# A change to a kernel

A Trainium2 kernel in Tile. Each change is traced through the code before it is run; then its result is given, and at the end why.

## The inputs

From the reference program:

~~~python
D_MODEL = 2048
BATCH = 1
SEQ = 256
DEPTH = 2
DEC_BATCH = 8
DEC_SEQ = 4
PAST_LEN = 2048
PAGE_SIZE = 128
S5_WIDTH = D_MODEL // 2
CONV_WIDTH = D_MODEL - S5_WIDTH
S5_GROUP_CH = 16
S5_GROUPS = S5_WIDTH // S5_GROUP_CH
S5_STATE = 64
IN_COLS = S5_WIDTH + 2 * CONV_WIDTH
CONV_K = 31
D_FF = (11 * D_MODEL) // 4
FFN_K = 3
PE_DIM = 256
LN_EPS = 1e-5
DT_MIN = 1e-3
DT_MAX = 1e-1
ALPHA = (2.0 * DEPTH) ** 0.25
BETA = (8.0 * DEPTH) ** -0.25
kernel_name = "hymba_s5_conformer_convffn_deepnorm_step"
~~~

The reference program's inputs, by name, type and shape:

~~~text
x_prompt: float32 [1, 256, 2048]
x_sample: float32 [8, 4, 2048]
state_s5_re: float32 [2, 8, 64, 64]
state_s5_im: float32 [2, 8, 64, 64]
cache_conv: float32 [2, 8, 30, 1024]
cache_ffn_conv: float32 [2, 8, 2, 11264]
p_prompt: float32 [2, 1, 256, 256]
p_sample: float32 [2, 8, 4, 256]
w_in: float32 [2, 2048, 3072]
s5_lam_re: float32 [2, 64, 64]
s5_lam_im: float32 [2, 64, 64]
s5_log_dt: float32 [2, 64]
s5_b_re: float32 [2, 64, 64, 16]
s5_b_im: float32 [2, 64, 64, 16]
s5_c_re: float32 [2, 64, 16, 64]
s5_c_im: float32 [2, 64, 16, 64]
s5_d: float32 [2, 64, 16]
s5_w_glu: float32 [2, 1024, 1024]
conv_w: float32 [2, 31, 1024]
conv_b: float32 [2, 1024]
conv_ln_g: float32 [2, 1024]
conv_ln_b: float32 [2, 1024]
w_out: float32 [2, 2048, 2048]
ln1_g: float32 [2, 2048]
ln1_b: float32 [2, 2048]
ffn_w_up: float32 [2, 2048, 11264]
ffn_conv_w: float32 [2, 3, 11264]
ffn_conv_b: float32 [2, 11264]
ffn_w_down: float32 [2, 5632, 2048]
ln2_g: float32 [2, 2048]
ln2_b: float32 [2, 2048]
pe_w: float32 [2, 256, 2048]
pe_w_gate: float32 [2, 2048, 2048]
ln3_g: float32 [2, 2048]
ln3_b: float32 [2, 2048]
~~~

## The kernel

This version passes the check below. Parts that the changes do not touch are left out, as marked.

~~~python
from contextlib import ExitStack
import concourse.bass as bass
import concourse.tile as tile
from concourse import mybir
from concourse.masks import make_identity
F32 = mybir.dt.float32
F32R = mybir.dt.float32r
I32 = mybir.dt.int32
AF = mybir.ActivationFunctionType
OP = mybir.AluOpType
P = 128
DM = 2048
KD = DM // P
SEQ = 256
NB = 8
NT = 4
TOK = SEQ + NB * NT
DEPTH = 2
GROUPS = 64
ST = 64
CIN = 16
NPAIR = GROUPS // 2
S5C = 8
CVC = 8
CK = 31
FF = 44
FH = (15, 15, 14)
PEK = 2
EPS = 1e-5
ALPHA = (2.0 * DEPTH) ** 0.25
CW = 30 + SEQ + 1
CS = CK - 1 + NT + 1
CBW = CW + NB * CS
STW = CBW - 3
EW = 2 + SEQ + NB * 6
TG = TOK // 3
STEP = 4
NCH = TOK // STEP
UB = 8
SB = 8
SPLIT_AHEAD = 2
RAW_BUFS = 4
SUB_BUFS = 5
LO_BUFS = 4
RATE = (0.45, 0.45)
SETUP_RATE = 0.6
BANK = 1400.0
TICK = 2
U_LAG = 4000.0
BACK_LAG = 4000.0
LOAD_LAG = 4000.0
PS_LAG = 1500.0
PJ_LAG = 2500.0
W1 = 8
LOOK = 1
EV_GAP = 8
NATIVE = 8
U4_CUT = (4,12)
PRM = {}
_o = 0
for _n, _w in (("ln1_g", 16), ("ln1_b", 16), ("ln2_g", 16), ("ln2_b", 16),
               ("conv_b", 8), ("conv_ln_g", 8), ("conv_ln_b", 8), ("s5_d", 8),
               ("ffn_conv_w0", 88), ("ffn_conv_w1", 88), ("ffn_conv_w2", 88), ("ffn_conv_b", 88)):
    PRM[_n] = _o
    _o += _w
NPRM = _o
NMIX = PRM["ffn_conv_w0"]
EPARTS = ((0, 1, 2), (3, 4, 5, 6), (7,), (8, 9, 10), (11, 12, 13, 14), (15,))
def _order(mat, ms, ks, g):
    ms, ks = list(ms), list(ks)
    out = [(mat, k, m) for k in ks for m in ms[:g]]
    for m in ms[g:]:
        out += [(mat, k, m) for k in ks]
    return out
def layer_phases():
    ph = [("u0", _order("w_in", range(4), range(KD), 4))]
    for j in range(CVC):
        ph.append((f"p{j}", _order("w_in", [8 + j, 16 + j], range(KD), 0)))
        if j == 4:
            ph.append(("u1", _order("w_in", [4, 5], range(KD), 0)))
    ph.append(("u2", _order("w_in", [6], range(KD), 0)))
    ph.append(("u4", _order("w_in", [7], range(KD), 0)))
    ph.append(("oc", _order("w_out", range(KD), range(8, 16), 4)))
    ph.append(("g", _order("s5_w_glu", range(8), range(8), 4)))
    ph.append(("os", _order("w_out", range(KD), range(8), 4)))
    for z, ms in enumerate(EPARTS[:3]):
# ... lines 87 to 101 left out
PHASES = layer_phases()
NBLK = sum(len(b) for _, b in PHASES)
NUNIT = NBLK // UB
assert NUNIT * UB == NBLK
class Meter:
    def __init__(self, core, eng):
        self.core, self.eng = core, eng
    def __getattr__(self, name):
        f = getattr(self.eng, name)
        def call(out, *args, **kw):
            n = 1
            for d in out.shape[1:]:
                n *= d
            self.core.dve_t += 70.0 + n / 0.96
            return f(out, *args, **kw)
        return call
class Pair:
    def __init__(self, *t):
        self.t = t
    def __getitem__(self, ix):
        return self.t[ix[1]]
class Core:
    def __init__(self, tc, a, ctx):
        self.tc, self.nc, self.a, self.ctx = tc, tc.nc, a, ctx
        self.V = Meter(self, tc.nc.vector)
        self.pe_t = self.pe_l = self.dve_t = 0.0
        self.scan = None
        self.rate = SETUP_RATE
        self.bg = []
        self.late, self.timed = [], []
# ... lines 132 to 140 left out
    def stream_dma(self, upto):
        upto = min(upto, self.nblk // UB - 1)
        while self.next_dma <= upto:
            u = self.next_dma
            t = self.wp.tile([P, UB * P], F32, tag="wraw", name="wraw", bufs=RAW_BUFS)
            self.nc.sync.dma_start(t, self.a["wts"][u])
            self.raw[u] = t
            self.next_dma += 1
    def stream_hi(self, upto):
        upto = min(upto, self.nblk // SB - 1)
        while self.next_hi <= upto:
# ... lines 152 to 159 left out
            hi = self.wp.tile([P, SB * P], F32R, tag="whi", name="whi", bufs=SUB_BUFS)
# ... lines 161 to 163 left out
    def stream_lo(self, upto):
        upto = min(upto, self.nblk // SB - 1)
        while self.next_lo <= upto:
# ... lines 167 to 171 left out
            lo = self.wp.tile([P, SB * P], F32R, tag="wlo", name="wlo", bufs=LO_BUFS)
# ... lines 173 to 176 left out
    def next_block(self):
# ... lines 178 to 188 left out
        return [w[:, o * P:(o + 1) * P] for w in self.sub[s]]
    def start(self, gen, rate):
        b = [gen, rate, 0.0]
        self.bg.append(b)
        return b
    def defer(self, n, fn):
        self.late.append([n, fn])
    def at(self, ns, fn):
        self.timed.append((self.pe_t + ns, fn))
    def run_timed(self, force=False):
        for x in list(self.timed):
            if force or x[0] <= self.pe_t:
                self.timed.remove(x)
                x[1]()
    def flush(self):
        while self.late:
            self.late.pop(0)[1]()
    def tick(self):
        for x in self.late:
            x[0] -= 1
        while self.late and self.late[0][0] <= 0:
            self.late.pop(0)[1]()
        self.run_timed()
        if self.scan:
            self.scan[2] = min(self.scan[2] + self.rate * (self.pe_t - self.pe_l), BANK)
            while self.scan and self.scan[2] > 0 and self.step(self.scan):
                pass
        self.pe_l = self.pe_t
        for b in list(self.bg):
            if b is self.scan:
                continue
            b[2] = min(b[2] + b[1], 2 * b[1])
            while b[2] > 0 and self.step(b):
                pass
    def step(self, b):
# ... lines 224 to 226 left out
        except StopIteration:
            if b in self.bg:
                self.bg.remove(b)
            if b is self.scan:
                self.scan = None
            return False
        if cost is None:
            return False
        b[2] -= self.dve_t - t if b is self.scan else cost
        return True
    def finish(self, b):
        while b in self.bg:
            self.step(b)
            self.run_timed(True)
    def both(self, main, side):
        on = [main, side]
        while on:
            for g in list(on):
                try:
                    x = next(g)
                except StopIteration:
                    on.remove(g)
                    break
                if x is not None:
                    yield x
                    break
            else:
                yield None
    def pipeline(self, n, stages):
        last = max(d for d, _ in stages)
        for t in range(n + last):
            for d, f in stages:
                if 0 <= t - d < n:
                    f(t - d)
            if t >= last:
                yield
    def lazy(self, gen):
        self.lz, self.lz_n = gen, 0
    def need(self, k):
        while self.lz is not None and self.lz_n <= k + LOOK:
            try:
                next(self.lz)
                self.lz_n += 1
            except StopIteration:
                self.lz = None
    def acc_tile(self):
        while self.evq and self.evq[0][0] <= self.acc_n - 5:
            self.evict()
        self.acc_n += 1
        return self.ps.tile([P, 512], F32, tag="acc", name="acc", bufs=5)
    def evict(self):
        self.evq.pop(0)[1]()
        self.ev_pos = self.pos
    def sums(self, blocks):
        tot = {}
        for _, k, m in blocks:
            tot[m] = tot.get(m, 0) + 1
        return tot, {m: 0 for m in tot}, {}
    def run(self, blocks, xs, evac, sums=None, wide=False):
        nc = self.nc
        tot, seen, accs = sums or self.sums(blocks)
        for _, k, m in blocks:
            w = self.next_block()
            if m not in accs:
                if wide and len(accs) == 4:
                    accs[m] = (1 << 30, self.ps.tile([P, 512], F32, tag="one", name="acc5", bufs=1))
# ... lines 293 to 298 left out
            if len(w) == 1:
                self.pe_t += 485.0
                nc.tensor.matmul(out, w[0], self.x32[k], start=first, stop=last)
            else:
                xh, xl = xs(k)
                self.pe_t += 369.0
                nc.tensor.matmul(out, w[0], xh, start=first, stop=False)
                nc.tensor.matmul(out, w[0], xl, start=False, stop=False)
                nc.tensor.matmul(out, w[1], xh, start=False, stop=last)
            seen[m] += 1
            if last:
                a, t = accs.pop(m)
                self.evq.append((a, lambda m=m, t=t: evac(m, t[:, :TOK])))
            if self.evq and self.pos - self.ev_pos >= EV_GAP:
                self.evict()
        while self.evq:
            self.evict()
    def ln_begin(self, n):
        return {"n": n, "i": 0}
    def ln_tile(self, tag, bufs=1):
        return self.lp.tile([P, TOK], F32, tag=tag, name=tag, bufs=bufs)
    def ln_banks(self, st, n):
        if st["n"] != DM:
            return [self.acc_tile() for _ in range(n)]
        t = self.ps.tile([P, 2, 512], F32, tag="two", name="lnp", bufs=1)
        return [t[:, i] for i in range(n)]
    def ln_acc(self, st, v, last=False):
        nc = self.nc
        i = st["i"]
        st["i"] += 1
        if i == 0:
            def mean():
                cps = self.ln_banks(st, 1)[0]
                nc.tensor.matmul(cps[:, :TOK], self.ones_1, v, start=True, stop=True)
                st["c"], st["s1"], st["s2"] = self.ln_tile("ln_c"), self.ln_tile("ln_s1"), self.ln_tile("ln_s2")
                nc.scalar.activation(st["c"], cps[:, :TOK], AF.Copy, scale=1.0 / P)
                st["v0"] = v
            def first():
                self.V.tensor_tensor(v, v, st["c"], OP.subtract)
                nc.scalar.activation(st["s2"], v, AF.Square)
# ... lines 339 to 341 left out
        def shift():
            if not (last and st.get("pre")):
                self.V.tensor_tensor(v, v, st["c"], OP.subtract)
            st["q"] = self.ln_tile("ln_q", 1)
            nc.scalar.activation(st["q"], v, AF.Square)
        def add():
            if last:
                st["tail"] = (v, st["q"])
                return
            self.V.tensor_tensor(st["s1"], st["v0"] if i == 1 else st["s1"], v, OP.add)
            self.V.tensor_tensor(st["s2"], st["s2"], st["q"], OP.add)
        self.defer(1, shift)
        self.defer(2, add)
    def ln_pre(self, st, v, scale=1.0):
        def pre():
            st["pre"] = True
            self.V.scalar_tensor_tensor(v, v, scale, st["c"], op0=OP.mult, op1=OP.subtract)
        self.defer(3, pre)
    def ln_finish(self, st, fill=None, keep=False):
        nc = self.nc
        fill = fill or (lambda i: None)
        V = self.V
        full, col = self.ones_d, self.ones_d[:, 0:1]
# ... lines 365 to 368 left out
        for k, ss in enumerate(((st["s1"], st["s2"]), tail)):
# ... lines 370 to 373 left out
            if k == 0:
                fill(0)
        nc.tensor.matmul(b1[:, :TOK], full, st["s1"], start=True, stop=False)
        nc.tensor.matmul(b1[:, :TOK], full, tail[0], start=False, stop=True)
        fill(1)
        q, t, w = [self.lp.tile([TG, 3], F32, tag=f"ln_n{k}", name=f"ln_n{k}", bufs=1) for k in range(3)]
        e = self.lp.tile([TG, 6], F32, tag="ln_ne", name="ln_ne", bufs=1)
        yi = self.lp.tile([TG, 3], I32, tag="ln_ni", name="ln_ni", bufs=1)
# ... lines 382 to 396 left out
        dg = self.lp.tile([TG, 3, TG], F32, tag="ln_dg", name="ln_dg", bufs=1)
# ... lines 398 to 400 left out
        nc.tensor.matmul(b0[:, 8:8 + TOK], self.ones_1[:TG], dg.rearrange("p z t -> p (z t)"),
                         start=True, stop=True)
        st["md"], st["r"] = b1[:, :TOK], b0[:, 8:8 + TOK]
        if keep:
# ... lines 405 to 408 left out
    def ln_sub(self, st, v):
        nc = self.nc
        self.V.tensor_tensor(v, v, st["md"], OP.subtract)
    def ln_scale(self, st, v):
        t = self.ln_tile("ln_d", 2)
        self.V.tensor_tensor(t, v, st["r"], OP.mult)
        return t
    def split_hi(self, k, src, scale=1.0):
        self.nc.scalar.activation(self.xh[k], src, AF.Copy, scale=scale)
    def split_lo(self, k, src, scale=1.0):
        if scale == 1.0:
            self.V.tensor_tensor(self.xl[k], src, self.xh[k].bitcast(F32), OP.subtract)
        else:
            self.V.scalar_tensor_tensor(self.xl[k], src, scale, self.xh[k].bitcast(F32),
                                                op0=OP.mult, op1=OP.subtract)
    def split_x(self, k, src, scale=1.0):
        self.split_hi(k, src, scale)
        self.split_lo(k, src, scale)
    def xs(self, k):
        self.need(k)
        return self.xh[k], self.xl[k]
    def prm(self, name, i):
        if name in ("ln3_g", "ln3_b"):
            return self.ln3[:, self.layer, int(name == "ln3_b"), i:i + 1]
        o = PRM[name] + i
        if o >= NMIX:
            return self.parf[:, o - NMIX:o - NMIX + 1]
        return self.par[:, o:o + 1]
    def ln_layer(self, st, which, fill=None):
# ... lines 438 to 440 left out
        def norm(m):
            t = self.ln_scale(st, self.x32[m])
            g, b = gb[m]
            nc.scalar.activation(self.xh[m], t, AF.Identity, bias=b, scale=g)
            nc.scalar.activation(self.x32[m], t, AF.Identity, bias=b, scale=g)
        def low(m):
            self.V.tensor_tensor(self.xl[m], self.x32[m], self.xh[m].bitcast(F32), OP.subtract)
        self.lazy(self.pipeline(KD, ((0, lambda m: self.ln_sub(st, self.x32[m])), (1, norm), (3, low))))
        self.need(-LOOK)
        if fill:
            fill(2)
    def setup(self, mp):
        nc, a = self.nc, self.a
        C = DEPTH * NPAIR
        V = self.V
# ... lines 456 to 458 left out
        def tl(w=C):
            k = -(-w // C)
            while used[0] + k > room[0][1]:
                room.pop(0)
                used[0] = 0
            o = used[0] * C
            used[0] += k
            return room[0][0][:, o:o + w]
        par = tl(3 * C)
        nc.gpsimd.dma_start(par, a["s5par"])
        lr, li, ld = par[:, 0:C], par[:, C:2 * C], par[:, 2 * C:3 * C]
        dt, x1, th, em1, s1 = tl(), tl(), tl(), tl(), tl()
        MG = 12582912.0
        def exp_parts(x, y, n, r, acc, si):
            V.tensor_scalar(y, x, -87.0, 88.0, op0=OP.max, op1=OP.min)
            V.tensor_scalar(n, y, 1.4426950408889634, MG, op0=OP.mult, op1=OP.add)
            V.tensor_scalar(n, n, -MG, None, op0=OP.add)
            V.scalar_tensor_tensor(r, n, -0.693145751953125, y, op0=OP.mult, op1=OP.add)
            V.scalar_tensor_tensor(r, n, -1.4286068203094172e-06, r, op0=OP.mult, op1=OP.add)
            V.tensor_scalar(acc, r, 1.0 / 40320.0, None, op0=OP.mult)
            for f in (5040.0, 720.0, 120.0, 24.0, 6.0, 2.0, 1.0):
                V.scalar_tensor_tensor(acc, acc, 1.0 / f, r, op0=OP.add, op1=OP.mult)
            V.tensor_scalar(si.bitcast(I32), n, 127.0, 8388608.0, op0=OP.add, op1=OP.mult)
            return acc, si
# ... lines 483 to 491 left out
        thr = mp.tile([P, C], F32R, tag="yw", name="thr", bufs=1)
# ... lines 493 to 508 left out
        yield None
        nc.scalar.activation(sn, f, AF.Sin, scale=6.283185307179586)
        nc.scalar.activation(sh, f, AF.Sin, scale=3.141592653589793)
        yield None
        p, s = exp_parts(x1, *w)
# ... lines 514 to 547 left out
        def cmul(o, x, y, n):
            w = [u[:, :n] for u in u1]
            y = [v.rearrange("p (k c) -> p k c", k=1).to_broadcast([P, n, C]) for v in y]
            V.tensor_tensor(w[0], x[0], y[0], OP.mult)
            V.tensor_tensor(w[1], x[1], y[1], OP.mult)
            V.tensor_tensor(o[0], w[0], w[1], OP.subtract)
            V.tensor_tensor(w[0], x[0], y[1], OP.mult)
            V.tensor_tensor(w[1], x[1], y[0], OP.mult)
            V.tensor_tensor(o[1], w[0], w[1], OP.add)
# ... lines 557 to 564 left out
        tp = self.ps.tile([P, 512], F32, tag="one", name="tp", bufs=1)
        for s in range(4):
            for i in range(2):
                for g in range(2):
                    h = slice(g * ST, (g + 1) * ST)
                    lhs = self.q[h, i] if s == 3 else qs[i][h, 2 - s]
                    o = (2 * s + i) * ST
                    nc.tensor.matmul(tp[h, o:o + ST], lhs, self.ident[h, h], start=True, stop=True,
                                     tile_position=(g * ST, g * ST))
        self.pe_t += 1700.0
        yield from self.wait(1500.0)
        qt = tl(4 * P)
        V.tensor_copy(qt, tp)
        nc.gpsimd.dma_start(self.qd, qt)
    def wait(self, ns):
        t = self.pe_t + ns
        for _ in range(40):
            if self.pe_t >= t:
                return
            yield None
    def until(self, t):
        yield from self.wait(t - self.pe_t)
    def stack_tile(self, mp):
        return mp.tile([P, 4, STW], F32, tag="stack", name="stack", bufs=1)
    def s5(self, l, mp):
        nc, a = self.nc, self.a
        V, G = self.V, nc.gpsimd
        N4 = 4 * NCH
        def once(n, shp):
            return mp.tile(shp, F32, name=n, tag=n, bufs=1)
        fin = once("fin", [P, NPAIR, 2, 9])
        h0 = once("h0", [P, NPAIR, 2, NB])
        self.sm = {"e": once("em", [P, 4, 2, P]), "o": once("om", [P, 4, 2, P])}
        em, om = self.sm["e"], self.sm["o"]
        tm = once("tm", [P, 4, P])
        pw = once("pw", [P, 4, 2, 5, CIN])
        bs = once("bsm", [P, 4, 2, 2, CIN])
        kp = once("kp", [P, 7, 2, CIN])
        H = once("hin", [P, 2, 4, NCH])
        d0 = once("sd0", [P, 2, 4, NCH])
        nc.gpsimd.dma_start(h0, a["h0"][l])
        if l == 0:
            self.rate = SETUP_RATE
            yield from self.setup(mp)
        G.memset(om, 0.0)
        G.memset(bs, 0.0)
        G.memset(kp[:, 0:3], 0.0)
        G.memset(H[:, :, :, 0:1], 0.0)
        def cols(c):
            return slice(l * NPAIR + 4 * c, l * NPAIR + 4 * c + 4)
        def work(shp):
            n = 1
            for d in shp[1:]:
                n *= d
            t = mp.tile([P, 2 * N4], F32, tag="sw", name="sw", bufs=4)[:, :n]
            if len(shp) == 3:
                return t.rearrange("p (a b) -> p a b", b=shp[2])
            return t.rearrange("p (a b c) -> p a b c", b=shp[2], c=shp[3])
        def initial():
            hw = mp.tile([P, NPAIR, NB], F32, name="hw", tag="yw")
            shp = [P, NPAIR, NB]
            sl = slice(l * NPAIR, (l + 1) * NPAIR)
            ar, ai = [self.aP[:, i, 3, sl].rearrange("p (c o) -> p c o", o=1).to_broadcast(shp) for i in range(2)]
            fr, fi = fin[:, :, 0, 1:], fin[:, :, 1, 1:]
            G.tensor_tensor(fr, h0[:, :, 0], ar, OP.mult)
            G.tensor_tensor(hw, h0[:, :, 1], ai, OP.mult)
            G.tensor_tensor(fr, fr, hw, OP.subtract)
            G.tensor_tensor(fi, h0[:, :, 1], ar, OP.mult)
            G.tensor_tensor(hw, h0[:, :, 0], ai, OP.mult)
            G.tensor_tensor(fi, fi, hw, OP.add)
        def load_e(c, eng):
            bt = mp.tile([P, 4, 2, ST], F32, name="sbt", tag="sbt", bufs=1)
            eng.dma_start(bt, a["s5b"][l, c])
            qb = mp.tile([P, 4, 2, ST], F32, name="sqb", tag="sqb", bufs=1)
            for s in range(4):
                for g in range(2):
                    r0 = g * 2 * NPAIR + l * NPAIR + 4 * c
                    w = self.qd[r0:r0 + 4, s * P:(s + 1) * P]
                    src = bass.AP(tensor=w.tensor, offset=w.offset, ap=[[0, CIN], [4 * P, 4], [1, P]])
                    o = 32 * s + CIN * g
                    eng.dma_start(qb[o:o + CIN].rearrange("p q i s -> p q (i s)"), src)
            return bt, qb
        def load_o(c, eng):
            cc = mp.tile([P, 4, 2, CIN], F32, name="scc", tag="scc", bufs=1)
            eng.dma_start(cc, a["s5c"][l][:, 4 * c:4 * c + 4])
            bc = mp.tile([P, 4, 2, CIN], F32, name="sbc", tag="sbc", bufs=1)
            eng.dma_start(bc, a["s5bs"][l][:, 4 * c:4 * c + 4])
            return cc, bc
        def load_u(c):
            us = mp.tile([P, 4, NCH], F32, name="ust", tag="ust", bufs=2)
            d = self.u_d[c][0].rearrange("(q c) s n -> c q s n", q=4)
            for s in range(4):
                nc.sync.dma_start(us[32 * s:32 * s + 32], d[:, :, s])
            return us
        def make_e(bt, qb):
# ... lines 660 to 666 left out
            yield 1.0
            mf = m.rearrange("p q i s -> p (q i) s")
            ef = em.rearrange("p q i m -> p (q i) m")
            for g in range(2):
                nc.scalar.activation(ef[:, :, g * ST:(g + 1) * ST], mf, AF.Copy, scale=self.mask2[:, g:g + 1])
        def make_o(c, cc, bc):
            sl = cols(c)
            shp = [P, 4, 4, 2 * CIN]
            m1, m2 = work(shp), work(shp)
            cb = cc.rearrange("p q i o -> p q (i o)").rearrange("p q (k w) -> p q k w", k=1).to_broadcast(shp)
            ap = [self.aP[:, i, :, sl].rearrange("p k q -> p q k").rearrange("p q (k o) -> p q k o", o=1)
                  .to_broadcast(shp) for i in range(2)]
            V.tensor_tensor(m1, cb, ap[0], OP.mult)
            V.tensor_tensor(m2, cb, ap[1], OP.mult)
            yield 1.0
            V.tensor_tensor(pw[:, :, 0, 1:5], m1[:, :, :, :CIN], m2[:, :, :, CIN:], OP.subtract)
            V.scalar_tensor_tensor(pw[:, :, 1, 1:5], m1[:, :, :, CIN:], -1.0, m2[:, :, :, :CIN],
                                   op0=OP.mult, op1=OP.subtract)
            nc.scalar.activation(pw[:, :, 0, 0], cc[:, :, 0], AF.Copy)
            nc.scalar.activation(pw[:, :, 1, 0], cc[:, :, 1], AF.Copy, scale=-1.0)
            yield 1.0
            shp = [P, 4, 2 * CIN]
            s1, s2 = work(shp), work(shp)
            bb = bc.rearrange("p q i o -> p q (i o)")
            qq = [self.q[:, i, sl].rearrange("p (q o) -> p q o", o=1).to_broadcast(shp) for i in range(2)]
            V.tensor_tensor(s1, bb, qq[0], OP.mult)
            V.tensor_tensor(s2, bb, qq[1], OP.mult)
            for g in range(2):
                h = slice(g * ST, (g + 1) * ST)
                V.tensor_tensor(bs[h, :, 0, g], s1[h, :, :CIN], s2[h, :, CIN:], OP.subtract)
                V.tensor_tensor(bs[h, :, 1, g], s1[h, :, CIN:], s2[h, :, :CIN], OP.add)
            yield 1.0
            yield from self.wait(PJ_LAG)
            kps = self.ps.tile([P, 512], F32, tag="one", name="kps", bufs=1)
            self.pe_t += 400.0
            for i in range(2):
                for q in range(4):
                    nc.tensor.matmul(kps[32 * q:32 * q + 32, :4 * CIN], bs[:, q, i].rearrange("p g c -> p (g c)"),
                                     pw[:, q, i, 0:4].rearrange("p k o -> p (k o)"), start=(i == 0), stop=(i == 1),
                                     tile_position=(0, 32 * q))
            kv = kps[:, :4 * CIN].rearrange("p (k o) -> p k o", o=CIN)
            for g in range(2):
                nc.scalar.activation(kp[:, 3:7, g], kv, AF.Copy, scale=self.mask2[:, g:g + 1])
            yield None
            k0 = kp[:, 3].rearrange("p g o -> p (g o)")
            V.scalar_tensor_tensor(k0, self.eye, self.prm("s5_d", c), k0, op0=OP.mult, op1=OP.add)
            kd = self.dp.tile([P, 7 * 2 * CIN], F32, tag="k_d", name="k_d", bufs=2)
            G.dma_start(kd, kp.rearrange("p k g o -> p (k g o)"))
            while state["p"] < c - 1:
                yield None
            of = om.rearrange("p q i (r g o) -> p (q i) r g o", g=2, o=CIN)
            pf = pw.rearrange("p q i k o -> p (q i) k o")
            for g in range(2):
                h = slice(g * ST, (g + 1) * ST)
                nc.scalar.activation(of[h, :, :, g], pf[h, :, 1:5], AF.Copy)
            kw = kd.rearrange("(q c) w -> c q w", q=4)
            def back():
                for s in range(4):
                    nc.sync.dma_start(tm[32 * s:32 * s + 32], kw[:, :, (3 - s) * 32:(3 - s) * 32 + P])
                state["o"] = c
            self.at(BACK_LAG, back)
        def tables(c):
            tb = mp.tile([P, 2, N4], I32, tag="stb", name="stb", bufs=1)
            shp = [P, 4, NCH]
            f = self.fint[:, cols(c)].rearrange("p (q o) -> p q o", o=1).to_broadcast(shp)
            n = self.tix.rearrange("p (o n) -> p o n", o=1).to_broadcast(shp)
            tv = tb.rearrange("p k (q n) -> p k q n", n=NCH)
            G.tensor_tensor(tv[:, 1], n, f, OP.mult)
            G.tensor_tensor(tb[:, 0], tb[:, 1], self.quart.to_broadcast([P, N4]), OP.add)
            m = self.mag[:, cols(c)].rearrange("p (q o) -> p q o", o=1).to_broadcast(shp)
            k = self.keep.rearrange("p (o n) -> p o n", o=1).to_broadcast(shp)
            for i in range(2):
                G.tensor_tensor(d0[:, i], k, m, OP.mult)
            f = tb.bitcast(F32)
            nc.scalar.activation(f, tb, AF.Sin, scale=6.283185307179586 / 4294967296.0)
            return f
        def inject(us):
            v = self.ps.tile([P, 2, 512], F32, tag="two", name="bu", bufs=1)
            self.pe_t += 1100.0
            for q in range(4):
                for i in range(2):
                    nc.tensor.matmul(v[:, i, q * NCH:(q + 1) * NCH], em[:, q, i], us[:, q], start=True, stop=True)
            return v
        def scan(c, v, tb):
            G.tensor_copy(H[:, 0, :, SEQ // STEP:], h0[:, 4 * c:4 * c + 4, 0])
            G.tensor_copy(H[:, 1, :, SEQ // STEP:], h0[:, 4 * c:4 * c + 4, 1])
            shp = [P, 2, N4]
            cosb, sinb = [tb[:, k:k + 1].to_broadcast(shp) for k in range(2)]
            A, B = work(shp), work(shp)
            V.tensor_tensor(A, v[:, :, :N4], cosb, OP.mult)
            V.tensor_tensor(B, v[:, :, :N4], sinb, OP.mult)
            yield 1.0
            V.tensor_tensor(A[:, 0], A[:, 0], B[:, 1], OP.add)
            V.tensor_tensor(A[:, 1], A[:, 1], B[:, 0], OP.subtract)
            yield 1.0
            Af = A.rearrange("p r t -> p (r t)")
            V.tensor_tensor_scan(Af, d0.rearrange("p r q n -> p (r q n)"), Af, 0.0, OP.mult, OP.add)
            yield 1.0
            V.tensor_tensor(B, A, cosb, OP.mult)
            yield 1.0
            V.tensor_tensor(A, A, sinb, OP.mult)
            yield 1.0
            Av, Bv = [t.rearrange("p r (q n) -> p r q n", n=NCH) for t in (A, B)]
            e = SEQ // STEP
            V.tensor_tensor(H[:, 0, :, 1:e], Bv[:, 0, :, 0:e - 1], Av[:, 1, :, 0:e - 1], OP.subtract)
            V.tensor_tensor(H[:, 1, :, 1:e], Av[:, 0, :, 0:e - 1], Bv[:, 1, :, 0:e - 1], OP.add)
            yield 1.0
            def final():
                f = fin[:, 4 * c:4 * c + 4]
                G.tensor_tensor(f[:, :, 0, 0:1], Bv[:, 0, :, e - 1:e], Av[:, 1, :, e - 1:e], OP.subtract)
                G.tensor_tensor(f[:, :, 1, 0:1], Av[:, 0, :, e - 1:e], Bv[:, 1, :, e - 1:e], OP.add)
                for i in range(2):
                    G.tensor_tensor(f[:, :, i, 1:], f[:, :, i, 1:], Bv[:, i, :, e:], OP.add)
            return final
        def project(c, us):
            y = self.ps.tile([P, 512], F32, tag="one", name="y", bufs=1)
            self.pe_t += 1600.0
            for q in range(4):
                o = y[:, q * NCH:(q + 1) * NCH]
                nc.tensor.matmul(o, tm[:, q], us[:, q], start=True, stop=False)
                nc.tensor.matmul(o, om[:, q, 0], H[:, 0, q], start=False, stop=False)
                nc.tensor.matmul(o, om[:, q, 1], H[:, 1, q], start=False, stop=True)
            return y
        def gelu(c, y):
            y5 = mp.tile([P, N4], F32, tag="y5", name="y5", bufs=1)
            w = mp.tile([P, N4], F32, tag="yw", name="yw", bufs=1)
            nc.scalar.activation(w, y[:, :N4], AF.Square)
            nc.scalar.activation(y5, y[:, :N4], AF.Copy)
            nc.scalar.activation(w, w, AF.Identity, bias=1.0, scale=0.044715)
            yield from self.wait(1500.0)
            V.tensor_tensor(w, w, y5, OP.mult)
            nc.scalar.activation(w, w, AF.Tanh, scale=0.7978845608028654)
            yield from self.wait(1000.0)
            V.scalar_tensor_tensor(w, w, 1.0, y5, op0=OP.add, op1=OP.mult)
            d = self.dp.tile([P, 4, NCH], F32, tag="y_d", name="y_d", bufs=2)
            G.dma_start(d, w.rearrange("p (q n) -> p q n", n=NCH))
            dv = d.rearrange("(r c) q n -> c r q n", r=4)
            u = self.u32[c].rearrange("p (r n) -> p r n", r=4)
            def back():
                for q in range(4):
                    nc.sync.dma_start(u[32 * q:32 * q + 32], dv[:, :, q])
                self.gdone.append((c, self.pe_t + LOAD_LAG))
            self.at(BACK_LAG, back)
        state = {"i": -1, "p": -1, "e": -1, "o": -1}
        def prep():
            go = load_o(0, G)
            ge = load_e(0, G)
            if l == 0:
                yield from self.wait(4000.0)
            for c in range(S5C):
                while state["i"] < c - 1:
                    yield None
                yield from make_e(*ge)
                state["e"] = c
                if c + 1 < S5C:
                    self.at(2000.0, lambda: nxt.append(load_e(c + 1, nc.sync)))
                yield from make_o(c, *go)
                if c + 1 < S5C:
                    go = load_o(c + 1, nc.sync)
                    while not nxt:
                        yield None
                    ge = nxt.pop()
                    yield from self.wait(3000.0)
            self.rate = RATE[l]
        def main():
            us = {}
            initial()
            tb = tables(0)
            for c in range(S5C):
                if c not in us:
                    while c not in self.u_d:
                        yield None
                    yield from self.until(self.u_d[c][1])
                    us[c] = load_u(c)
                    yield from self.wait(LOAD_LAG)
                while state["e"] < c:
                    yield None
                self.rate = RATE[l]
                v = inject(us[c])
                state["i"] = c
                if c + 1 in self.u_d and self.u_d[c + 1][1] <= self.pe_t:
                    us[c + 1] = load_u(c + 1)
                yield from self.wait(PS_LAG)
                final = yield from scan(c, v, tb)
                if c + 1 < S5C:
                    tb = tables(c + 1)
                yield from self.wait(PJ_LAG)
                final()
                while state["o"] < c:
                    yield None
                y = project(c, us.pop(c))
                state["p"] = c
                yield from self.wait(PS_LAG)
                yield from gelu(c, y)
        nxt = []
        yield from self.both(main(), prep())
        nc.gpsimd.dma_start(a["fin"][l], fin)
    def mixer(self, l, ph):
        nc, a = self.nc, self.a
        V = self.V
        with self.tc.tile_pool(name="mx", bufs=1) as mp:
            self.u32 = [mp.tile([P, TOK], F32, name=f"u32_{c}", tag=f"u32_{c}") for c in range(S5C)]
            cvo = [mp.tile([P, TOK], F32, name=f"cvo_{c}", tag=f"cvo_{c}") for c in range(CVC)]
            self.u_d, self.gdone = {}, []
            scan = self.scan = self.start(self.s5(l, mp), 0.0)
            def ev_u(m, acc):
                t = mp.tile([P, STEP, NCH], F32, tag="cvt", name="ut", bufs=3)
                nc.scalar.activation(t, acc.rearrange("p (n s) -> p s n", s=STEP), AF.Copy)
                d = self.dp.tile([P, STEP, NCH], F32, tag=f"u_d{m}", name=f"u_d{m}", bufs=1)
                nc.gpsimd.dma_start(d, t)
                self.u_d[m] = (d, self.pe_t + U_LAG)
            self.run(ph["u0"], self.xs, ev_u)
            cst = self.ln_begin(CVC * P)
            stacks, cbuf = {}, {}
            def stack(j):
                cb = cbuf.pop(j)
                d = self.dp.tile([P, CBW], F32, tag="cb_d", name="cb_d", bufs=2)
                nc.gpsimd.dma_start(d, cb)
                cw = mp.tile([P, 4, 8, 32], F32, tag="cw", name="cw", bufs=1)
                nc.gpsimd.dma_start(cw, a["convw"][l, j])
                out = self.stack_tile(mp)
                for s in range(4):
                    nc.gpsimd.dma_start(out[32 * s:32 * s + 32], d[:, s:s + STW].rearrange("(b c) w -> c b w", b=4))
                nc.gpsimd.dma_start(a["convo"][l, j], cb)
                stacks[j] = (out, cw)
            def window(t, b, off):
                w = t[:, b, off:off + (NB - 1) * CS + NT]
                return bass.AP(tensor=w.tensor, offset=w.offset, ap=[list(w.ap[0]), [CS, NB], [1, NT]])
            def conv(j):
                st, cw = stacks.pop(j)
                o = self.acc_tile()
                for k in range(8):
                    self.tick()
                    self.pe_t += 640.0
                    for b in range(4):
                        nc.tensor.matmul(o[32 * b:32 * b + 32, :SEQ], cw[:, b, k], st[:, b, 4 * k:4 * k + SEQ],
                                         start=(k == 0), stop=False, tile_position=(0, 32 * b))
                    for b in range(4):
                        nc.tensor.matmul(o[32 * b:32 * b + 32, SEQ:TOK], cw[:, b, k], window(st, b, CW + 4 * k),
                                         start=False, stop=(k == 7), tile_position=(0, 32 * b))
                nc.scalar.activation(cvo[j], o[:, :TOK], AF.Identity, bias=self.prm("conv_b", j))
                self.ln_acc(cst, cvo[j], j == CVC - 1)
            for j in range(CVC):
                cb = mp.tile([P, CBW], F32, tag="cbuf", name="cbuf", bufs=1)
                nc.gpsimd.dma_start(cb, a["convi"][l, j])
                cbuf[j] = cb
                part = {}
                def ev(m, acc):
                    t = mp.tile([P, TOK], F32, tag="cvt", name="cvt", bufs=3)
# ... lines 916 to 921 left out
                    def glu():
                        V.scalar_tensor_tensor(cb[:, 30:30 + SEQ], t[:, :SEQ], 1.0, v[:, :SEQ],
                                               op0=OP.add, op1=OP.mult)
                        new = cb[:, CW:].rearrange("p (b t) -> p b t", t=CS)[:, :, CK - 1:CK - 1 + NT]
                        V.scalar_tensor_tensor(new, t[:, SEQ:].rearrange("p (b t) -> p b t", t=NT), 1.0,
                                               v[:, SEQ:].rearrange("p (b t) -> p b t", t=NT),
                                               op0=OP.add, op1=OP.mult)
# ... lines 929 to 940 left out
            def fill(z):
                if cut[z] < cut[z + 1]:
                    self.run(ph["u4"][cut[z]:cut[z + 1]], self.xs, ev_u, sums)
            fill(0)
            self.flush()
            self.ln_finish(cst, lambda z: z and fill(z), keep=True)
            th = {}
            def c_norm(j):
                t = self.ln_scale(cst, cvo[j])
                nc.scalar.activation(cvo[j], t, AF.Identity, bias=self.prm("conv_ln_b", j),
                                     scale=self.prm("conv_ln_g", j))
                nc.scalar.activation(t, cvo[j], AF.Tanh, scale=0.5)
                th[j] = t
            def c_silu(j):
                V.scalar_tensor_tensor(cvo[j], th.pop(j), 1.0, cvo[j], op0=OP.add, op1=OP.mult)
                self.split_hi(j, cvo[j], 0.5)
            self.lazy(self.pipeline(CVC, ((0, lambda j: self.ln_sub(cst, cvo[j])), (1, c_norm), (2, c_silu),
                                          (3, lambda j: self.split_lo(j, cvo[j], 0.5)))))
            def ev_oc(m, acc):
                V.scalar_tensor_tensor(self.x32[m], self.x32[m], ALPHA, acc, op0=OP.mult, op1=OP.add)
                if m >= 4:
                    split_g()
            def split_g(force=False):
                while self.gdone and (force or self.gdone[0][1] <= self.pe_t):
                    c = self.gdone.pop(0)[0]
                    self.split_x(8 + c, self.u32[c])
                    gsplit.add(c)
            def xs_g(k):
                split_g()
                while k not in gsplit:
                    self.step(scan)
                    self.run_timed(True)
                    split_g(True)
                return self.xs(8 + k)
            gsplit = set()
            self.need(-LOOK)
            fill(2)
            self.run(ph["oc"], lambda k: self.xs(k - 8), ev_oc)
            def ev_g(m, acc):
                t = mp.tile([P, TOK], F32, tag="cvt", name="gt", bufs=3)
                nc.scalar.activation(t, acc, AF.Tanh, scale=0.25)
                w = mp.tile([P, TOK], F32, tag="cvt", name="gt", bufs=3)
                V.scalar_tensor_tensor(w.rearrange("p (n s) -> p s n", s=STEP),
                                       t.rearrange("p (s n) -> p s n", s=STEP), 1.0,
                                       self.u32[m].rearrange("p (s n) -> p s n", s=STEP), op0=OP.add, op1=OP.mult)
                self.split_x(m, w, 0.25)
# ... lines 987 to 990 left out
            def ev_os(m, acc):
                V.tensor_tensor(self.x32[m], self.x32[m], acc, OP.add)
                self.ln_acc(st, self.x32[m], m == KD - 1)
                if m == 6:
                    self.ln_pre(st, self.x32[KD - 1])
            self.run(ph["os"], self.xs, ev_os)
        return st
    def load_p(self, l, mp):
        nc = self.nc
        self.phi = self.pp.tile([P, PEK, TOK], F32R, name="phi", tag="phi", bufs=1)
        self.plo = self.pp.tile([P, PEK, TOK], F32R, name="plo", tag="plo", bufs=1)
        p32 = mp.tile([P, PEK, TOK], F32, name="p32", tag="sw", bufs=4)
        nc.sync.dma_start(p32, self.a["pt"][l])
        nc.scalar.activation(self.phi, p32, AF.Copy)
        self.V.tensor_tensor(self.plo, p32, self.phi.bitcast(F32), OP.subtract)
    def embed_part(self, ph, z, e):
        self.run(ph[f"e{z}"], lambda k: (self.phi[:, k], self.plo[:, k]),
                 lambda m, acc: self.nc.scalar.activation(e[m % 8], acc, AF.Copy, scale=0.5))
    def ffn(self, l, ph, st, e8):
        nc, a = self.nc, self.a
        V = self.V
        with self.tc.tile_pool(name="ff", bufs=1) as fp:
            self.parf = fp.tile([P, NPRM - NMIX], F32, name="parf", tag="parf")
            nc.sync.dma_start(self.parf, a["prm"][l][:, NMIX:])
            NH = 2 * max(FH)
            ring = [fp.tile([P, EW], F32, name=f"fe{i}", tag=f"fe{i}") for i in range(3)]
            for t in ring:
                nc.gpsimd.memset(t[:, 0:2], 0.0)
            nh = max(FH)
            hh = [fp.tile([P, TOK], F32R, name=f"hh{i}", tag=f"hh{i}") for i in range(nh)]
            hl = [fp.tile([P, TOK], F32R, name=f"hl{i}", tag=f"hl{i}") for i in range(nh)]
            cnt = [0]
            half = {}
            def samp(t, o, n):
                return t[:, o:o + NB * 6].rearrange("p (b x) -> p b x", x=6)[:, :, :n]
            def ev_up(m, acc):
# ... lines 1027 to 1030 left out
                es = e[:, 2 + SEQ:].rearrange("p (b x) -> p b x", x=6)
                nc.gpsimd.tensor_copy(es[:, :, 0:2], cache[:, z])
                nc.scalar.activation(e[:, 2:2 + SEQ], acc[:, :SEQ], AF.Copy)
                nc.scalar.activation(es[:, :, 2:6], acc[:, SEQ:].rearrange("p (b t) -> p b t", t=NT), AF.Copy)
                o = fp.tile([P, EW], F32, tag="fo", name="fo", bufs=3)
# ... lines 1036 to 1040 left out
                V.scalar_tensor_tensor(o[:, :w], e[:, 0:EW - 2], self.prm("ffn_conv_w0", m), o[:, :w],
                                       op0=OP.mult, op1=OP.add)
                nc.gpsimd.tensor_copy(stage[:, z, :, 0], e[:, SEQ:EW:6])
                nc.gpsimd.tensor_copy(stage[:, z, :, 1], e[:, SEQ + 1:EW:6])
                if m < FF:
                    half[j] = o
                    return
                g = half.pop(j)
                th = fp.tile([P, EW], F32, tag="fth", name="fth", bufs=3)
# ... lines 1050 to 1057 left out
                V.scalar_tensor_tensor(hl[i], h, 0.5, hh[i].bitcast(F32), op0=OP.mult, op1=OP.subtract)
            self.ln_layer(st, 1, lambda z: self.embed_part(ph, z, e8))
            st = self.ln_begin(DM)
            def ev_d0(m, acc):
                V.scalar_tensor_tensor(self.x32[m], self.x32[m], ALPHA, acc, op0=OP.mult, op1=OP.add)
            def ev_dn(m, acc):
                V.tensor_tensor(self.x32[m], self.x32[m], acc, OP.add)
                if last:
                    self.ln_acc(st, self.x32[m], m == KD - 1)
                    if m == 6:
                        self.ln_pre(st, self.x32[KD - 1])
            j0 = 0
            for h, n in enumerate(FH):
                last = h == len(FH) - 1
                cache = fp.tile([P, NH, NB, 2], F32, name="fcache", tag="fcache")
                nc.sync.dma_start(cache[:, :2 * n], a["ffni"][l][:, j0:j0 + n].rearrange("p j g b t -> p (j g) b t"))
                stage = fp.tile([P, NH, 9, 2], F32, name="fstage", tag="fstage")
                self.run(ph[f"up{h}"], self.xs, ev_up, wide=True)
                nc.gpsimd.dma_start(a["ffno"][l][:, j0:j0 + n].rearrange("p j g b t -> p (j g) b t"), stage[:, :2 * n])
                self.run(ph[f"dn{h}"], lambda k: (hh[k - j0], hl[k - j0]), ev_d0 if h == 0 else ev_dn)
                j0 += n
        return st
    def samp4(self, t):
        w = t[:, SEQ + 2:SEQ + 2 + (NB - 1) * 6 + NT]
        return bass.AP(tensor=w.tensor, offset=w.offset, ap=[list(w.ap[0]), [6, NB], [1, NT]])
    def embed(self, l, ph, st, e8):
        nc, a = self.nc, self.a
        V = self.V
        with self.tc.tile_pool(name="pg", bufs=1) as ep:
            e = e8 + [ep.tile([P, TOK], F32, name=f"e{m}", tag=f"e{m}") for m in range(8, KD)]
            self.ln_layer(st, 2, lambda z: self.embed_part(ph, 3 + z, e[8:]))
            st3 = self.ln_begin(DM)
            def ev(m, acc):
                t = ep.tile([P, TOK], F32, tag="et", name="et", bufs=2)
                nc.scalar.activation(t, acc, AF.Tanh, scale=0.5)
                V.scalar_tensor_tensor(t, t, 1.0, e[m], op0=OP.add, op1=OP.mult)
                V.scalar_tensor_tensor(self.x32[m], self.x32[m], 1.0 if m == KD - 1 else ALPHA, t,
                                       op0=OP.mult, op1=OP.add)
                self.ln_acc(st3, self.x32[m], m == KD - 1)
                if m == 6:
                    self.ln_pre(st3, self.x32[KD - 1], ALPHA)
            self.run(ph["pg"], self.xs, ev, wide=True)
        if l + 1 < DEPTH:
            self.ln_layer(st3, 3)
            return
        self.ln_finish(st3)
        def out(m):
            t = self.ln_scale(st3, self.x32[m])
            nc.scalar.activation(self.x32[m], t, AF.Identity, bias=self.prm("ln3_b", m), scale=self.prm("ln3_g", m))
            nc.sync.dma_start(a["y"][m], self.x32[m])
        for _ in self.pipeline(KD, ((0, lambda m: self.ln_sub(st3, self.x32[m])), (1, out))):
            pass
    def build(self):
        nc, tc, a = self.nc, self.tc, self.a
        ctx = self.ctx
        self.pp = ctx.enter_context(tc.tile_pool(name="pp", bufs=1))
        self.wp = ctx.enter_context(tc.tile_pool(name="wp", bufs=1))
        self.lp = ctx.enter_context(tc.tile_pool(name="lp", bufs=1))
        self.ps = ctx.enter_context(tc.tile_pool(name="ps", bufs=1, space=bass.MemoryType.PSUM))
        self.dp = ctx.enter_context(tc.tile_pool(name="dp", bufs=1, space=bass.MemoryType.DRAM))
        pp = self.pp
        self.x32 = [pp.tile([P, TOK], F32, name=f"x32_{k}") for k in range(KD)]
        self.xh = [pp.tile([P, TOK], F32R, name=f"xh_{k}") for k in range(KD)]
        self.xl = [pp.tile([P, TOK], F32R, name=f"xl_{k}") for k in range(KD)]
        self.ones_d = pp.tile([P, P], F32, name="ones_d")
        self.ones_1 = pp.tile([P, P], F32, name="ones_1")
        self.ident = pp.tile([P, P], F32, name="ident")
        self.quart = pp.tile([P, 1], I32, name="quart")
        self.tix = pp.tile([P, NCH], I32, name="tix")
        self.keep = pp.tile([P, NCH], F32, name="keep")
        self.eye = pp.tile([P, 32], F32, name="eye")
        for k in range(KD):
            nc.sync.dma_start(self.x32[k], a["xt"][k])
            if k % 2 and k < 2 * RAW_BUFS:
                self.stream_dma(k // 2)
        nc.vector.memset(self.ones_d, 1.0 / DM)
        nc.vector.memset(self.ones_1, 1.0)
        warm = self.lp.tile([P, 1], F32, tag="warm", name="warm", bufs=1)
        nc.scalar.activation(warm, self.ones_1[:, 0:1], AF.Silu)
        make_identity(nc, self.ident)
        nc.gpsimd.memset(self.quart, 1 << 30)
        e = SEQ // STEP
        nc.gpsimd.iota(self.tix[:, :e], pattern=[[STEP, e]], base=0, channel_multiplier=0)
        nc.gpsimd.memset(self.tix[:, e:], 0)
        nc.gpsimd.memset(self.keep, 0.0)
        nc.gpsimd.memset(self.keep[:, 1:e], 1.0)
        nc.gpsimd.tensor_tensor(self.eye, self.ident[:, 0:32], self.ident[:, 32:64], OP.add)
        for k in (64, 96):
            nc.gpsimd.tensor_tensor(self.eye, self.eye, self.ident[:, k:k + 32], OP.add)
        self.lazy(self.pipeline(KD, ((0, lambda k: self.split_hi(k, self.x32[k])),
                                     (1, lambda k: self.split_lo(k, self.x32[k])))))
        self.ln3 = pp.tile([P, DEPTH, 2, KD], F32, name="ln3")
        nc.sync.dma_start(self.ln3, a["ln3"])
        self.mask2 = pp.tile([P, 2], F32, name="mask2")
        nc.sync.dma_start(self.mask2, a["mask2"])
        C = DEPTH * NPAIR
        self.mag = pp.tile([P, C], F32, name="mag")
        self.aP = pp.tile([P, 2, 4, C], F32, name="aP")
        self.q = pp.tile([P, 2, C], F32, name="q")
        self.fint = pp.tile([P, C], I32, name="fint")
        self.qd = self.dp.tile([P, 4 * P], F32, name="q_d")
        ph = dict(PHASES)
        for l in range(DEPTH):
            self.layer = l
            self.par = pp.tile([P, NMIX], F32, name="par", tag="par", bufs=1)
            nc.sync.dma_start(self.par, a["prm"][l][:, :NMIX])
            st = self.mixer(l, ph)
            with tc.tile_pool(name="e8", bufs=1) as ep:
                e8 = [ep.tile([P, TOK], F32, name=f"e{m}", tag=f"e{m}") for m in range(8)]
# ... lines 1167 to 1169 left out
def hybrid_kernel(tc, a):
    with tc.manual_schedule(), ExitStack() as ctx:
        Core(tc, a, ctx).build()
# ... lines 1173 to 1187 left out
    def feat(xp, xs):
        x = np.concatenate([xp.reshape(SEQ, -1), xs.reshape(NB * NT, -1)], 0)
        return np.ascontiguousarray(x.T)
# ... lines 1191 to 1195 left out
        def put(name, v):
            v = v.reshape(-1, P).T
            prm[l, :, PRM[name]:PRM[name] + v.shape[1]] = v
# ... lines 1199 to 1205 left out
    def st(v):
        return v.reshape(DEPTH, NPAIR, 2, ST).transpose(2, 3, 0, 1).reshape(P, DEPTH * NPAIR)
# ... lines 1208 to 1212 left out
    def by_state(names, order):
        v = np.stack([f[n].transpose(order).reshape(DEPTH, NPAIR, 2, ST, CIN) for n in names], 2)
        return v.transpose(0, 3, 4, 1, 2, 5).reshape(DEPTH, P, NPAIR, 2, CIN)
# ... lines 1216 to 1237 left out
OUTS = {
# ... lines 1239 to 1257 left out
def kernel(**inputs):
    import concourse.bacc as _bacc
    from concourse.bass_utils import run_bass_kernel_spmd as _run
    nc = _bacc.Bacc("TRN2", target_bir_lowering=False, num_devices=1)
    packed = _pack(inputs)
    arrays, a = {}, {}
    for name, v in packed.items():
        arrays[f"in_{name}_dram"] = v
        a[name] = nc.dram_tensor(f"in_{name}_dram", v.shape, F32, kind="ExternalInput").ap()
    for i, (name, shape) in enumerate(OUTS.items()):
        a[name] = nc.dram_tensor(f"out_{i}_dram", shape, F32, kind="ExternalOutput").ap()
# ... lines 1269 to 1273 left out
~~~

## The check

Each version is built for the chip and then run in the instruction-level simulator with its race detector on. The run must end, and the outputs must be finite and agree with the reference within bounds. A version can fail by a data race, a semaphore race, a deadlock, NaN or inf, wrong values, a read of memory that it has not written, or a refusal by the build. The simulator fills memory that was never written with NaN and refuses most reads of bytes that still belong to an earlier tile. Tile gives a tile its slot at its first write; tiles of one tag take their slots in the order in which the code first writes them, while other ready work may be reordered; a deadlock over slots is found when the kernel is built.

## Change 1, to the kernel above

~~~diff
--- before.py
+++ after.py
@@ -47,10 +47,11 @@
 BANK = 1400.0
 TICK = 2
 U_LAG = 4000.0
-BACK_LAG = 4000.0
+BACK_LAG = 5000.0
 LOAD_LAG = 4000.0
 PS_LAG = 1500.0
-PJ_LAG = 2500.0
+PJ_LAG = 4500.0
+Q_LAG = 3000.0
 W1 = 8
 LOOK = 1
 EV_GAP = 8
@@ -603,13 +604,6 @@
         H = once("hin", [P, 2, 4, NCH])
         d0 = once("sd0", [P, 2, 4, NCH])
         nc.gpsimd.dma_start(h0, a["h0"][l])
-        if l == 0:
-            self.rate = SETUP_RATE
-            yield from self.setup(mp)
-        G.memset(om, 0.0)
-        G.memset(bs, 0.0)
-        G.memset(kp[:, 0:3], 0.0)
-        G.memset(H[:, :, :, 0:1], 0.0)
         def cols(c):
             return slice(l * NPAIR + 4 * c, l * NPAIR + 4 * c + 4)
         def work(shp):
@@ -697,6 +691,8 @@
                 V.tensor_tensor(bs[h, :, 1, g], s1[h, :, CIN:], s2[h, :, :CIN], OP.add)
             yield 1.0
             yield from self.wait(PJ_LAG)
+            while state["y"]:
+                yield None
             kps = self.ps.tile([P, 512], F32, tag="one", name="kps", bufs=1)
             self.pe_t += 400.0
             for i in range(2):
@@ -738,11 +734,11 @@
             for i in range(2):
                 G.tensor_tensor(d0[:, i], k, m, OP.mult)
             f = tb.bitcast(F32)
-            nc.scalar.activation(f, tb, AF.Sin, scale=6.283185307179586 / 4294967296.0)
+            self.at(2500.0, lambda: nc.scalar.activation(f, tb, AF.Sin, scale=6.283185307179586 / 4294967296.0))
             return f
         def inject(us):
             v = self.ps.tile([P, 2, 512], F32, tag="two", name="bu", bufs=1)
-            self.pe_t += 1100.0
+            self.pe_t += 1670.0
             for q in range(4):
                 for i in range(2):
                     nc.tensor.matmul(v[:, i, q * NCH:(q + 1) * NCH], em[:, q, i], us[:, q], start=True, stop=True)
@@ -780,7 +776,7 @@
             return final
         def project(c, us):
             y = self.ps.tile([P, 512], F32, tag="one", name="y", bufs=1)
-            self.pe_t += 1600.0
+            self.pe_t += 2520.0
             for q in range(4):
                 o = y[:, q * NCH:(q + 1) * NCH]
                 nc.tensor.matmul(o, tm[:, q], us[:, q], start=True, stop=False)
@@ -792,6 +788,7 @@
             w = mp.tile([P, N4], F32, tag="yw", name="yw", bufs=1)
             nc.scalar.activation(w, y[:, :N4], AF.Square)
             nc.scalar.activation(y5, y[:, :N4], AF.Copy)
+            state["y"] = False
             nc.scalar.activation(w, w, AF.Identity, bias=1.0, scale=0.044715)
             yield from self.wait(1500.0)
             V.tensor_tensor(w, w, y5, OP.mult)
@@ -807,12 +804,13 @@
                     nc.sync.dma_start(u[32 * q:32 * q + 32], dv[:, :, q])
                 self.gdone.append((c, self.pe_t + LOAD_LAG))
             self.at(BACK_LAG, back)
-        state = {"i": -1, "p": -1, "e": -1, "o": -1}
+        state = {"i": -1, "p": -1, "e": -1, "o": -1, "y": False}
         def prep():
-            go = load_o(0, G)
-            ge = load_e(0, G)
             if l == 0:
-                yield from self.wait(4000.0)
+                yield from self.wait(Q_LAG)
+            ge = load_e(0, nc.sync)
+            yield from self.wait(LOAD_LAG)
+            go = go0
             for c in range(S5C):
                 while state["i"] < c - 1:
                     yield None
@@ -854,11 +852,20 @@
                 final()
                 while state["o"] < c:
                     yield None
+                state["y"] = True
                 y = project(c, us.pop(c))
                 state["p"] = c
                 yield from self.wait(PS_LAG)
                 yield from gelu(c, y)
         nxt = []
+        G.memset(bs, 0.0)
+        G.memset(kp[:, 0:3], 0.0)
+        G.memset(H[:, :, :, 0:1], 0.0)
+        go0 = load_o(0, nc.gpsimd)
+        if l == 0:
+            self.rate = SETUP_RATE
+            yield from self.setup(mp)
+        G.memset(om, 0.0)
         yield from self.both(main(), prep())
         nc.gpsimd.dma_start(a["fin"][l], fin)
     def mixer(self, l, ph):
~~~

### Trace

1. The diff, hunk by hunk.
   - Constants: `BACK_LAG` 4000 to 5000, `PJ_LAG` 2500 to 4500, new `Q_LAG = 3000.0`. These pace emission only.
   - `s5` head: removes the setup call and the memsets of `om`, `bs`, `kp`, `H`.
   - `make_o`: spins on `state["y"]` before `kps` (PSUM tag `one`, one buffer).
   - `tables`: the in-place Sin over `tb` (tag `stb`, one buffer) goes through `self.at(2500.0, ...)`.
   - `inject` and `project`: `pe_t` estimates rise.
   - `gelu`: clears `state["y"]` after the two reads of `y`.
   - `prep`: the first `load_e` moves to `nc.sync` after a wait; `go = go0`.
   - `main`: sets `state["y"] = True` before `project`.
   - `s5` tail: memsets of `bs`, `kp`, `H`, then `go0` (tags `scc`, `sbc`), then setup, then `memset(om)`.

2. Lags. They enter only `wait` and `at`. `wait` ends when `pe_t >= t` or after 40 yields, so no larger value can spin for ever. The kernel runs under `manual_schedule`, so a longer lag moves an instruction later in emission order. The question is then whether some tile's last access moves behind the next first write of its tag; steps 7 and 8 take this up.

3. Moved memsets. Does setup write `bs`, `kp` or `H` after they are zeroed? They are locals of `s5`, and `setup(mp)` receives only `mp` and `self`. The tiles published to it are `self.sm = {"e": ..., "o": ...}`, that is `em` and `om`. The scratch choice (lines 456 to 458) is left out, but `om`, the one it can reach that needs zeros, is still cleared after setup. `em` needs none: `make_e` copies into `ef[:, :, g * ST:(g + 1) * ST]` for g = 0 and 1, columns 0 to 127, the whole row. `H` column 0 gets its zero; scan writes columns 1 to 63 and 64 to 71, so all 72 are written. `bs` gets its diagonal halves from `make_o`, the rest from the memset. `kp` has rows 0:3 zero, 3:7 from the two masked copies.

4. New names. `go0` is bound before `self.both(main(), prep())` starts either generator, so the closure in `prep` finds it. `state` and `nxt` exist before any generator body runs. `load_o(0, nc.gpsimd)` fills `scc` and `sbc`; the next writers of those tags come from `load_o(c + 1, nc.sync)`, emitted after `yield from make_o(c, *go)` has emitted every read. `initial()` still runs after setup, so `self.aP` is written before it is used, and `tables(0)` likewise finds `fint` and `mag`.

5. `load_e(0, nc.sync)` reads `self.qd`, which setup writes by `nc.gpsimd.dma_start(self.qd, qt)`. Are two issuing queues enough to lose the order? The Trainium skill says DMAs are ordered by a completion semaphore, never by a queue. Tile creates that wait from the tracked read of the `qd` tile, and the loads for c = 1 to 7 use the same expression on sync. `Q_LAG` is therefore pacing, not the guard. Could the sync queue block on it in a cycle? The write depends on `tp` matmuls and a vector copy, all emitted earlier. Every dependency points backward.

6. Deferred Sin. Can `scan` be emitted before it, using integer phases as floats? Trip 0: `tables(0)` queues it at T + 2500. `load_u(0)` is followed by `wait(LOAD_LAG)`, which yields at least once, and `wait(PS_LAG)` follows `inject`. Middle trip: `tables(c + 1)` is followed at once by `wait(PJ_LAG)`, due at T + 4500. `tick` calls `run_timed()` before stepping the scan, and inside one tick prep can bump `pe_t` by 400 for `kps`; so the tick start was at T + 4100 or later and had already fired the 2500 entry. In `xs_g` and `finish` each `step` is followed by `run_timed(True)`, and the wait yields before any scan, so it fires after the first step. Trip 7 calls no further `tables`.
   The 40-yield cap: a conv tick adds 640, and a matmul block at least 369, so 40 yields cover far more than 2500. Whether a left-out place ticks without advancing `pe_t` is not shown.
   The lambda binds `f` and `tb` of its own call, after `f` was rebound to the bitcast. `tables(c + 1)` overwrites `stb` after scan(c) emitted its last `sinb` read, and `final` does not touch `tb`.

7. `state["y"]`. Is there a host-loop deadlock? Main sets it True with `project`, then passes `wait(PS_LAG)` and two ScalarE reads to False; nothing there depends on prep. Before it main spins on `state["o"] < c`, but the flag is False then, so prep for that c passes its loop and queues `back`. In `both`, when main yields None the side is stepped, so neither starves. In PSUM, `kps` now always follows the emitted reads of `y`, and `y` follows the copies of `kps`, emitted right after its matmuls with no yield between. Tag `one` is safe: the loop closes a window where `kps` could be emitted ahead of the reads of an earlier `y`.

8. Other tags over the longer lags.
   - `sw`, four buffers: A and B live until `final()`. While they wait, prep takes `m1`, `m2`, then `s1`, `s2`, after the reads of `m1` and `m2` are emitted; A, B and two more make four. `make_e`'s share is left out. Prep cannot pass to trip c + 2 before `inject(c + 1)`, which follows `final`. Lengthening both `PJ_LAG` waits adds no tile.
   - `y_d`, a DRAM tile: d(c + 2) comes two trips after d(c); one trip includes 1500 + 4500 + 1500 + 2500 ns of waits, above 5000, or forced `run_timed(True)` steps. `back(c)` is emitted first.
   - `k_d`, a DRAM tile: kd(c + 2) requires `inject(c + 1)`, after project(c), after `state["o"] >= c`, which `back(c)` sets.
   - `tm`: `back(c)` is queued only after the loop on `state["p"] < c - 1`, so project(c - 1) has been emitted.
   - `yw`: hw, thr and w keep their order.

9. Late events at the end. `back(7)` with 5000 ns: `xs_g` loops until chunk k is in `gsplit`, forcing timed entries, and `gdone` is appended inside `back` after its DMAs. `u32[7]` is therefore never split before its load is emitted.

10. Weighing. The riskiest new access is scan's read of `tb`, whose Sin is now emitted later; `self.run_timed()` ahead of the scan in `tick`, with 2500 below 4000 and 4500, closes it. The moved memsets are closed by `om` staying after setup. No new operand form appears, and arithmetic is unchanged. What remains is setup's hidden scratch choice and ticks not shown. The forecast is a pass.

Verdict before the run: it passes the check (chance of passing: 85 in 100).

### Result

The version passed the check.

## Why change 1 passed

A near version deadlocked:

~~~text
DeadlockException: Deadlock detected!
Tile kps_2684 (needed by I-2685, InstMatmult from kernel.py::698) is waiting for a slot of tag 'one' of pool 'ps' (bufs=1); all of that tag's slots are held by y_2664.
Tile wraw_2731 (needed by I-2732, InstDMACopy from kernel.py::147) is waiting for a slot of tag 'wraw' (without tag= or offset=, a tile's tag is its name) of pool 'wp' (bufs=4); all of that tag's slots are held by wraw_2453, wraw_2487, wraw_2520, wraw_2658.
If the tiles on a line above must be live at the same time, raise bufs= for their tag or give some of them another tag.
  line 1272, in kernel: with tile.TileContext(nc) as tc:
~~~

From that version to this one:

~~~diff
--- before.py
+++ after.py
@@ -692,4 +692,6 @@
             yield 1.0
             yield from self.wait(PJ_LAG)
+            while state["y"]:
+                yield None
             kps = self.ps.tile([P, 512], F32, tag="one", name="kps", bufs=1)
             self.pe_t += 400.0
@@ -787,4 +789,5 @@
             nc.scalar.activation(w, y[:, :N4], AF.Square)
             nc.scalar.activation(y5, y[:, :N4], AF.Copy)
+            state["y"] = False
             nc.scalar.activation(w, w, AF.Identity, bias=1.0, scale=0.044715)
             yield from self.wait(1500.0)
@@ -802,5 +805,5 @@
                 self.gdone.append((c, self.pe_t + LOAD_LAG))
             self.at(BACK_LAG, back)
-        state = {"i": -1, "p": -1, "e": -1, "o": -1}
+        state = {"i": -1, "p": -1, "e": -1, "o": -1, "y": False}
         def prep():
             if l == 0:
@@ -850,4 +853,5 @@
                 while state["o"] < c:
                     yield None
+                state["y"] = True
                 y = project(c, us.pop(c))
                 state["p"] = c
~~~

PSUM tag `one` has `bufs=1`, and `kps` and `y` share it. `project` fills `y`, then main passes `yield from self.wait(PS_LAG)` before `gelu` emits the two ScalarE reads that free it. Prep runs in that gap.

In the near version nothing stopped prep from emitting `kps` there. The message says so: kps_2684 waits for tag 'one', "held by y_2664". The likely closing leg is ScalarE. The copies `nc.scalar.activation(kp[:, 3:7, g], kv, ...)` come straight after the `kps` matmuls, so they stand ahead of the reads of `y` under `manual_schedule`, and the Trainium skill gives ScalarE a strict FIFO. The copies need `kps`, `kps` needs the slot of `y`, and the reads of `y` stand behind the copies. The `wraw` line is likely a consequence: weight consumers stuck behind the stalled matmul.

Here `state["y"] = True` precedes `project`, `while state["y"]:` holds prep, and `state["y"] = False` follows both reads. The reverse order is safe because no yield separates the `kps` matmuls from their copies. The kernel before the change had no guard; only its lags kept the two apart. The deciding rule, one slot freed by the last read, comes from the message and the code.

On a chip. No chip run of this version is shown, and a pass in the simulator leaves that open.

The trace in hindsight. Step 7 decided the case: it found the window in which `kps` could be emitted ahead of the reads of an earlier `y`, showed that the flag closes it, and checked that the spin cannot itself hang. It did not spell out the ScalarE leg that would make that window a deadlock, and step 10 named scan's read of `tb` as the riskiest access, while the near version broke on tag `one`.

The pass settles, for this schedule in the simulator, the doubts resting on left-out lines: setup's scratch choice in step 3, ticks that might not advance `pe_t` in step 6, and `make_e`'s share of `sw` in step 8.

To carry over. When lags change between two interleaved generators that share a one-buffer PSUM tag under `manual_schedule`, check that every read of one tile is emitted before the other tile's first write, by a flag or by leaving no yield between, and not by timing alone.
